# A change to a kernel

A Trainium2 kernel in Tile for eight cores. Each change is traced through the code before it is run; then its result is given, and at the end why.

## The inputs

From the reference program:

~~~python
D_MODEL = 1024
BATCH = 1
SEQ = 256
DEPTH = 2
HEAD_DIM = 64
ROT_DIM = HEAD_DIM // 4
ROPE_THETA = 500000.0
QBLOCK = 128
EPS = 1e-6
MLA_HEADS = 8
MLA_Q_RANK = 256
MLA_KV_RANK = 128
MLA_NOPE = 64
MLA_ROPE = 32
MLA_V = 64
DIL_GROUPS = ((128, 1), (512, 4), (2048, 16))
DIL_HEADS = 4
DSA_HEADS = 8
IDX_HEADS = 8
IDX_DIM = 64
TOPK_MAX = 256
IN_SIZES = (MLA_Q_RANK, MLA_KV_RANK, MLA_ROPE,
            3 * DIL_HEADS * HEAD_DIM, 3 * DIL_HEADS * HEAD_DIM, 3 * DIL_HEADS * HEAD_DIM,
            DSA_HEADS * HEAD_DIM, HEAD_DIM, HEAD_DIM, IDX_HEADS * IDX_DIM, IDX_DIM, IDX_HEADS)
C_IN = sum(IN_SIZES)
N_BRANCH = 3
N_GROUPS = 4
EXPERTS_PER_GROUP = 8
N_EXPERTS = N_GROUPS * EXPERTS_PER_GROUP
TOP_K_SUB = 2
D_EXPERT = 256
kernel_name = "hybrid_mla_dilated_dsa_hmoe_deepnorm"
F32 = jnp.float32
_drawn_inputs = setup_float32
def setup_float32(seed: int = 0) -> dict:
    key = jax.random.key(0)
    ks = jax.random.split(key, 24)
    L, D = DEPTH, D_MODEL
    beta = (8 * DEPTH) ** -0.25
    def nrm(k, shape, scale):
        return jax.random.normal(k, shape, F32) * scale
    return {
        "x": nrm(ks[0], (BATCH, SEQ, D), 1.0),
        "w_in": nrm(ks[1], (L, D, C_IN), D ** -0.5),
        "q_norm_g": 1.0 + nrm(ks[2], (L, MLA_Q_RANK), 0.01),
        "w_uq": nrm(ks[3], (L, MLA_Q_RANK, MLA_HEADS * (MLA_NOPE + MLA_ROPE)), MLA_Q_RANK ** -0.5),
        "kv_norm_g": 1.0 + nrm(ks[4], (L, MLA_KV_RANK), 0.01),
        "w_ukv": nrm(ks[5], (L, MLA_KV_RANK, MLA_HEADS * (MLA_NOPE + MLA_V)), MLA_KV_RANK ** -0.5),
        "w_gate": nrm(ks[6], (L, D, N_BRANCH * D), D ** -0.5),
        "b_gate": nrm(ks[7], (L, N_BRANCH * D), 0.01),
        "w_a": nrm(ks[8], (L, MLA_HEADS * MLA_V, D), beta * (MLA_HEADS * MLA_V) ** -0.5),
        "w_b": nrm(ks[9], (L, DIL_HEADS * HEAD_DIM, D), beta * (DIL_HEADS * HEAD_DIM) ** -0.5),
        "w_c": nrm(ks[10], (L, DSA_HEADS * HEAD_DIM, D), beta * (DSA_HEADS * HEAD_DIM) ** -0.5),
        "w_o": nrm(ks[11], (L, D, D), beta * D ** -0.5),
        "ln1_g": 1.0 + nrm(ks[12], (L, D), 0.01),
        "ln1_b": nrm(ks[13], (L, D), 0.01),
        "w_group": nrm(ks[14], (L, D, N_GROUPS), D ** -0.5),
        "b_group": nrm(ks[15], (L, N_GROUPS), 0.01),
        "w_sub": nrm(ks[16], (L, D, N_EXPERTS), D ** -0.5),
        "b_sub": nrm(ks[17], (L, N_EXPERTS), 0.01),
        "w1": nrm(ks[18], (L, N_EXPERTS, D, D_EXPERT), D ** -0.5),
        "w3": nrm(ks[19], (L, N_EXPERTS, D, D_EXPERT), D ** -0.5),
        "w2": nrm(ks[20], (L, N_EXPERTS, D_EXPERT, D), beta * D_EXPERT ** -0.5),
        "ln2_g": 1.0 + nrm(ks[21], (L, D), 0.01),
        "ln2_b": nrm(ks[22], (L, D), 0.01),
    }
def setup_float32(seed=0):
    import zlib
    import numpy as np
    out = dict(_drawn_inputs(seed))
    spreads = {}
    factors = {'q_norm_g': 8.0,
     'kv_norm_g': 8.0,
     'b_gate': 8.0,
     'ln1_g': 3.029,
     'ln1_b': 2.994,
     'b_group': 7.02,
     'b_sub': 8.0,
     'ln2_g': 3.394,
     'ln2_b': 3.534}
    for name, (base, spread) in spreads.items():
        noise = np.random.default_rng([zlib.crc32(name.encode()), seed]).standard_normal(out[name].shape)
        drawn = base * np.exp(spread * noise) if base else spread * noise
        out[name] = jnp.asarray(drawn.astype(out[name].dtype))
    for name, factor in factors.items():
        out[name] = (out[name] * factor).astype(out[name].dtype)
    return out
def setup_inputs():
    return {k: jnp.asarray(v).astype(jnp.bfloat16) for k, v in setup_float32(0).items()}
~~~

## The kernel

This version passes the check below. Parts that the changes do not touch are left out, as marked.

~~~python
import numpy as np
import ml_dtypes
from concourse import mybir
import concourse.bass as bass
from concourse.expressions import smin, smax
G = [list(range(8))]
AF = mybir.ActivationFunctionType
OP = mybir.AluOpType
AX = mybir.AxisListType
BF = mybir.dt.bfloat16
F16 = mybir.dt.float16
F32 = mybir.dt.float32
ALPHA = 4.0 ** 0.25
NEG = -1.0e30
SENT = -3.0e38
EPS = 1e-6
K = 1024
ORDER = """
P P J P P L M X J M G J M G G J M k4 M k2 M k8 V V M k2 D M k2 M k4 D M k4 D M k4 M k2 B B S k8 S k4 S k2 B
"""
CORES = ("core_a", "core_b", "hbm")
def input_shard_spec():
    return {
        "w_gate": (None, None, CORES),
        "b_gate": (None, CORES),
        "w1": (None, CORES, None, None),
        "w3": (None, CORES, None, None),
        "w2": (None, CORES, None, None),
    }
def rope_tables():
    t = np.arange(256, dtype=np.float64)
    inv_p = 500000.0 ** (-np.arange(0, 16, 2, dtype=np.float64) / 16)
    inv_m = 500000.0 ** (-np.arange(0, 32, 2, dtype=np.float64) / 32)
    ap = t[:, None] * inv_p[None]
    am = t[:, None] * inv_m[None]
    return np.cos(ap), np.sin(ap), np.cos(am), np.sin(am)
def build_tables():
    cp, sp, cm, sm = rope_tables()
    rope_units = set(range(36, 45))
    for g in range(3):
        rope_units |= set(range(12 * g, 12 * g + 8))
    itab = np.zeros((128, 2, 256))
    for p in range(128):
        d = p % 64
        f = d % 8
        itab[p, 0] = cp[:, f] if d < 16 else 1.0
        if d < 16:
            itab[p, 1] = -sp[:, f] if d < 8 else sp[:, f]
    tab = np.zeros((8, 128, 2, 3, 256), np.float64)
    tab[:, :, 0] = 1.0
    for u in rope_units:
        r, i, h = u // 6, (u % 6) // 2, u % 2
        tab[r, 64 * h:64 * h + 64, :, i] = itab[0:64]
# ... lines 54 to 81 left out
    for pp in range(128):
        dd = pp % 32
        f = dd % 16
        ctab[pp, 0] = cm[:, f]
        ctab[pp, 1] = -sm[:, f] if dd < 16 else sm[:, f]
    cols["ktab"] = ctab.reshape(128, 512)
    cols["krt"] = np.concatenate([ctab[0:32, 0], ctab[0:32, 1], np.zeros((64, 256))])
# ... lines 89 to 95 left out
def kernel(tc, ins, outs):
# ... lines 97 to 109 left out
    with es:
# ... lines 111 to 114 left out
        reg = es.enter_context(tc.sbuf_pool(name="reg", bufs=1))
        tmp = es.enter_context(tc.sbuf_pool(name="tmp", bufs=1))
        psp = es.enter_context(tc.psum_pool(name="psp", bufs=5))
        psa = es.enter_context(tc.psum_pool(name="psa", bufs=1))
        psw = es.enter_context(tc.psum_pool(name="psw", bufs=1))
        def ps(name, dt=F32, n=512):
            return psp.tile([128, n], dt, name=name, tag="mm")
        def ps2(name):
            return psa.tile([128, 1024], F32, name=name, tag="acc")
        xn = reg.tile([128, 2, 1024], BF, name="xn", offset=0)
        nc.sync.dma_start(out=xn[:], in_=ins["x"][0].rearrange("(a p) d -> p a d", p=128))
        cc = cst.tile([128, const_np.shape[1]], F16, name="cc")
        nc.sync.dma_start(out=cc[:], in_=d_const[:, :])
        def C(k):
            o, n = off[k]
            return cc[:, o:o + n]
        W = [dict(), dict()]
        def touch(dst, src):
            if src is not None:
                nc.gpsimd.tensor_copy(dst, src)
        def load_proj(l, gate=None):
            win = wp2.tile([128, 8, 384], BF, name="win")
            touch(win[0:1, 0, 0:1], gate)
            src = ins["w_in"][l].rearrange("(k p) c -> p k c", p=128)
            nc.sync.dma_start(out=win[:], in_=src[:, :, bass.ds(wstart, 384)])
            W[l]["win"] = win
        def load_idx(l, gate=None):
            wx = wp2.tile([128, 8, 584], BF, name="wx")
            touch(wx[0:1, 0, 0:1], gate)
            nc.sync.dma_start(out=wx[:], in_=ins["w_in"][l].rearrange("(k p) c -> p k c", p=128)[:, :, 3360:3944])
            W[l].update(wx=wx)
        def prep_idx(l):
            wx = W[l]["wx"]
            wik = wp2.tile([128, 8, 2, 64], BF, name="wik")
            for j in range(2):
                nc.gpsimd.tensor_copy(wik[:, :, j, :], wx[:, :, 512:576])
            W[l].update(wik=wik)
        def load_gate(l, gate=None):
            wg = wp2.tile([128, 8, 384], BF, name="wg")
            touch(wg[0:1, 0, 0:1], gate)
            nc.sync.dma_start(out=wg[:], in_=ins["w_gate"][l].rearrange("(k p) c -> p k c", p=128))
            W[l].update(wg=wg)
        def load_mla(l, gate=None):
            wl = wp2.tile([128, 8, 448], BF, name="wl")
            touch(wl[0:1, 0, 0:1], gate)
            nc.sync.dma_start(out=wl[:, :, 0:416], in_=ins["w_in"][l].rearrange("(k p) c -> p k c", p=128)[:, :, 0:416])
            wuq = wp1.tile([128, 2, 768], BF, name="wuq")
            touch(wuq[0:1, 0, 0:1], gate)
            nc.sync.dma_start(out=wuq[:], in_=ins["w_uq"][l].rearrange("(k p) c -> p k c", p=128))
            wukv = wp1.tile([128, 1024], BF, name="wukv")
            touch(wukv[0:1, 0:1], gate)
            nc.sync.dma_start(out=wukv[:], in_=ins["w_ukv"][l])
            W[l].update(wl=wl, wuq=wuq, wukv=wukv)
        def prep_mla(l):
            wl, wuq, wukv = (W[l][n_] for n_ in ("wl", "wuq", "wukv"))
            nc.gpsimd.tensor_copy(wl[:, :, 416:432], wl[:, :, 400:416])
            nc.gpsimd.tensor_copy(wl[:, :, 432:448], wl[:, :, 384:400])
            wkv = wp2.tile([128, 2, 8, 64], BF, name="wkv")
            wk = wukv[:].rearrange("p (h s d) -> p h s d", h=8, s=2)
            for j in range(2):
                nc.gpsimd.tensor_copy(wkv[:, j], wk[:, :, j, :])
            psX = ps("psX", BF, 1024)
            for m in range(4):
                nc.tensor.transpose(psX[:, m * 128:(m + 1) * 128], wkv[:, 0, 2 * m:2 * m + 2].rearrange("p h d -> p (h d)"), identb[:])
            wkT = wp2.tile([128, 4, 128], BF, name="wkT")
            nc.any.tensor_copy(wkT[:].rearrange("p m d -> p (m d)"), psX[:, 0:512])
            wqn = wp2.tile([128, 2, 8, 64], BF, name="wqn")
            wqr = wp2.tile([128, 2, 2, 8, 32], BF, name="wqr")
            wq = wuq[:].rearrange("p k (h d) -> p k h d", h=8)
            nc.gpsimd.tensor_copy(wqn[:], wq[:, :, :, 0:64])
            nc.gpsimd.tensor_copy(wqr[:, 0], wq[:, :, :, 64:96])
            nc.gpsimd.tensor_copy(wqr[:, 1, :, :, 0:16], wq[:, :, :, 80:96])
            nc.gpsimd.tensor_copy(wqr[:, 1, :, :, 16:32], wq[:, :, :, 64:80])
            W[l].update(wkv=wkv, wkT=wkT, wqn=wqn, wqr=wqr)
        def load_router(l, gate=None):
            wr = wp2.tile([128, 8, 36], BF, name="wr")
            br = wp2.tile([32, 36], BF, name="br")
            touch(wr[0:1, 0, 0:1], gate)
            touch(wr[0:1, 0, 4:5], gate)
            touch(br[0:1, 0:1], gate)
            touch(br[0:1, 4:5], gate)
            nc.sync.dma_start(out=wr[:, :, 0:4], in_=ins["w_group"][l].rearrange("(k p) c -> p k c", p=128))
            nc.sync.dma_start(out=wr[:, :, 4:36], in_=ins["w_sub"][l].rearrange("(k p) c -> p k c", p=128))
            nc.sync.dma_start(out=br[:, 0:4], in_=ins["b_group"][l:l + 1].to_broadcast([32, 4]))
            nc.sync.dma_start(out=br[:, 4:36], in_=ins["b_sub"][l:l + 1].to_broadcast([32, 32]))
            W[l].update(wr=wr, br=br)
        def load_out(l, gate=None):
            wabc = wp1.tile([128, 10, 1024], BF, name="wabc")
            wo = wp1.tile([128, 8, 1024], BF, name="wo")
            for k, (a, b) in {"w_a": (0, 4), "w_b": (4, 6), "w_c": (6, 10)}.items():
                touch(wabc[0:1, a, 0:1], gate)
                nc.sync.dma_start(out=wabc[:, a:b], in_=ins[k][l].rearrange("(k p) c -> p k c", p=128))
            for h in range(2):
                touch(wo[0:1, 4 * h, 0:1], gate)
                nc.sync.dma_start(out=wo[:, 4 * h:4 * h + 4], in_=ins["w_o"][l, 512 * h:512 * h + 512].rearrange("(k p) c -> p k c", p=128))
            W[l].update(wabc=wabc, wo=wo)
        def load_moe13(l, gate=None):
            w1 = wp1.tile([128, 4, 8, 256], BF, name="w1")
            w3 = wp1.tile([128, 4, 8, 256], BF, name="w3")
            for e in range(4):
                touch(w1[0:1, e, 0, 0:1], gate)
                touch(w3[0:1, e, 0, 0:1], gate)
                nc.sync.dma_start(out=w1[:, e], in_=ins["w1"][l, e].rearrange("(k p) c -> p k c", p=128))
                nc.sync.dma_start(out=w3[:, e], in_=ins["w3"][l, e].rearrange("(k p) c -> p k c", p=128))
            W[l].update(w1=w1, w3=w3)
        def load_moe2(l, gate=None):
            w2 = wp1.tile([128, 4, 2, 1024], BF, name="w2")
            for e in range(4):
                touch(w2[0:1, e, 0, 0:1], gate)
                nc.sync.dma_start(out=w2[:, e], in_=ins["w2"][l, e].rearrange("(k p) c -> p k c", p=128))
            W[l].update(w2=w2)
        identb = cst.tile([128, 128], BF, name="identb")
        nc.vector.tensor_copy(identb[:], C("ident"))
        load_proj(0)
        wz = cst.tile([128, 512], BF, name="wz")
        nc.vector.memset(wz[:], 0.0)
        rt = cst.tile([128, 2, 3, 256], F16, name="rt")
        nc.sync.dma_start(out=rt[:], in_=d_tab[bass.ds(pid128, 128)].rearrange("p (a i t) -> p a i t", a=2, i=3))
        load_idx(0)
        load_gate(0)
        load_mla(0)
        mk = cst.tile([128, 4, 256], BF, name="mk")
        nc.sync.dma_start(out=mk[:], in_=d_mask[bass.ds(pid128, 128)].rearrange("p (a t) -> p a t", a=4))
        eye = cst.tile([128, 128], F32, name="eye")
        nc.sync.dma_start(out=eye[:], in_=d_eye[:, :])
        load_router(0)
        vb = cst.tile([128, 128], BF, name="vb")
        nc.vector.memset(vb[:], 0.0)
        nc.gpsimd.dma_start(out=vb[64:70, :], in_=ins["b_gate"][:, :].flatten().rearrange("(a p) -> a p", p=128))
        nc.gpsimd.dma_start(out=vb[70:74, :], in_=ins["q_norm_g"][:, :].flatten().rearrange("(a p) -> a p", p=128))
        nc.gpsimd.dma_start(out=vb[74:76, :], in_=ins["kv_norm_g"][:, :])
        for j, k in enumerate(("ln1_g", "ln1_b", "ln2_g", "ln2_b")):
            nc.gpsimd.dma_start(out=vb[16 * j:16 * j + 16, :], in_=ins[k][:, :].flatten().rearrange("(a p) -> a p", p=128))
        onesD = cst.tile([128, 3, 128], F32, name="onesD")
        nc.vector.memset(onesD[:, 0], 1.0 / 1024)
        nc.vector.memset(onesD[:, 1], 1.0 / 256)
        nc.vector.memset(onesD[:, 2], 1.0 / 128)
        ones32 = cst.tile([32, 128], F16, name="ones32")
        nc.vector.memset(ones32[:], 1.0)
        QBd = cst.tile([128, 3, 256], F16, name="QBd")
        QBc = cst.tile([128, 2, 128], F16, name="QBc")
        QBi = cst.tile([128, 2, 128], F16, name="QBi")
        QBq = cst.tile([128, 2, 4, 2, 32], F16, name="QBq")
        rep = cst.tile([64, 128], F32, name="rep")
        nc.vector.tensor_scalar(rep[:], C("delta")[0:64], 0.0, None, OP.is_gt)
        for t_ in (QBd, QBc, QBi, QBq):
            nc.gpsimd.memset(t_[:], 0.0)
        xg = act.tile([128, 8, 8, 32], F16, name="xg")
        for a in range(2):
            xps = ps("xps", BF, 1024)
            for t in range(8):
                nc.tensor.transpose(xps[:, t * 128:(t + 1) * 128], xn[:, a, t * 128:(t + 1) * 128], identb[:])
            for r in range(4):
                nc.vector.tensor_copy(
                    xg[:, 4 * a + r], xps[:].rearrange("p (t r c) -> p r t c", t=8, r=4)[:, r])
        x16 = act.tile([128, 8, 32], F16, name="x16")
        nc.vector.tensor_copy(x16[:].rearrange("p t c -> p (t c)"), xg[:].rearrange("p r t c -> p (r t c)")[:, bass.ds(pid * 256, 256)])
        ax = act.tile([128, 8, 32], F32, name="ax")
        nc.vector.tensor_scalar(ax[:].rearrange("p t c -> p (t c)"),
                                xg[:].rearrange("p r t c -> p r (t c)")[:, bass.ds(pid, 1), :].squeeze(1) if False else
                                xg[:].rearrange("p r t c -> p (r t c)")[:, bass.ds(pid * 256, 256)],
                                ALPHA, None, OP.mult)
        vps = ps("vps", BF, 1024)
        nc.tensor.transpose(vps[:, 0:128], vb[:], identb[:])
        pv = cst.tile([128, 128], F32, name="pv")
        nc.vector.tensor_copy(pv[:], vps[:, 0:128])
        hb = cst.tile([128, 6], F32, name="hb")
        nc.vector.tensor_scalar(hb[:], pv[:, 64:70], 0.5, None, OP.mult)
        def bcast(o, i, how, pat):
            with tc.collective(replica_groups=G, shared_outs=[o], sems=1) as c:
                inc = c.remote_dma_broadcast_einops(o, i, remote_sem=c.sems[0], **{how: pat})
                c.wait_inc(c.sems[0], inc, acquire=[o])
        def gather_x(x16):
            xg_ = act.tile([128, 8, 8, 32], F16, name="xg")
            bcast(xg_[:].rearrange("p r t c -> p r (t c)"), x16[:].rearrange("p t c -> p (t c)"),
                  "repeat", "R p f -> S p R f")
            return xg_
        I32 = mybir.dt.int32
        def rsqrt(v, n, name):
            y = tmp.tile([128, n], F32, name="rsy" + name)
            t = tmp.tile([128, n], F32, name="rst" + name)
            nc.vector.tensor_scalar(t[:].bitcast(I32), v.bitcast(I32), 1, None, OP.logical_shift_right)
            nc.vector.tensor_scalar(y[:].bitcast(I32), t[:].bitcast(I32), -1.0, float(0x5F3759DF), OP.mult, OP.add)
            for _ in range(2):
                nc.vector.scalar_tensor_tensor(t[:], y[:], -0.5, v, OP.mult, OP.mult)
                nc.vector.tensor_mul(t[:], t[:], y[:])
                nc.vector.scalar_tensor_tensor(y[:], t[:], 1.5, y[:], OP.add, OP.mult)
            return y
        def layer_norm(rr, goff, boff, l):
            nc.scalar.activation(rr[:, 1], rr[:, 0], AF.Square)
            red = tmp.tile([128, 2, 32], F32, name="red")
            for j in range(2):
                nc.vector.tensor_reduce(red[:, j], rr[:, j].rearrange("p t c -> p c t"), AX.X, OP.add)
            sp_ = ps("lnps")
            nc.tensor.matmul(sp_[:, 0:64], lhsT=onesD[:, 0], rhs=red[:].rearrange("p a c -> p (a c)"), start=True, stop=True)
            mu = tmp.tile([128, 32], F32, name="mu")
            nc.vector.tensor_copy(mu[:], sp_[:, 0:32])
            msq = tmp.tile([128, 32], F32, name="msq")
            nc.vector.tensor_mul(msq[:], mu[:], mu[:])
            var = tmp.tile([128, 32], F32, name="var")
            nc.vector.scalar_tensor_tensor(var[:], sp_[:, 32:64], EPS, msq[:], OP.add, OP.subtract)
            rstd = rsqrt(var[:], 32, "l")
            xc = reg.tile([128, 8, 32], F32, name="xc", offset=25 * K)
            nc.gpsimd.tensor_sub(xc[:], rr[:, 0], mu[:].unsqueeze(1).to_broadcast([128, 8, 32]))
            nc.gpsimd.tensor_mul(xc[:], xc[:], pv[:, goff + 8 * l:goff + 8 * l + 8].unsqueeze(2).to_broadcast([128, 8, 32]))
            nc.vector.tensor_mul(xc[:], xc[:], rstd[:].unsqueeze(1).to_broadcast([128, 8, 32]))
            bb = pv[:, boff + 8 * l:boff + 8 * l + 8].unsqueeze(2).to_broadcast([128, 8, 32])
            x16 = act.tile([128, 8, 32], F16, name="x16")
            nc.vector.tensor_add(x16[:], xc[:], bb)
            xo = act.tile([128, 8, 32], F32, name="xo")
            nc.vector.tensor_add(xo[:], xc[:], bb)
            ax_ = act.tile([128, 8, 32], F32, name="ax")
            nc.scalar.mul(ax_[:], xo[:], ALPHA)
            return x16, xo, ax_
        def softmax2(psS, name, dt=F16):
            nm = tmp.tile([128, 2], F32, name="nm" + name, tag="nm")
            nc.vector.tensor_reduce(nm[:], psS, AX.X, OP.max, negate=True)
            P = reg.tile([128, 2, 256], dt, name="P" + name, offset=20 * K if name == "a" else 24 * K)
            sm = tmp.tile([128, 2], F32, name="sm" + name, tag="sm")
            for q in range(2):
                nc.scalar.activation(P[:, q], psS[:, q], AF.Exp, bias=nm[:, q:q + 1], accum_out=sm[:, q:q + 1])
            rs = tmp.tile([128, 2], F32, name="rs" + name, tag="rs")
            nc.vector.reciprocal(rs[:], sm[:])
            for q in range(2):
                nc.vector.tensor_scalar(P[:, q], P[:, q], rs[:, q:q + 1], None, OP.mult)
            return P
        def transposed(P, name, dt=F16):
            psT = ps("psT" + name, dt, 512)
            idn = C("ident") if dt == F16 else eye[:]
            for q in range(2):
                for k in range(2):
                    nc.tensor.transpose(psT[:, (2 * q + k) * 128:(2 * q + k + 1) * 128], P[:, q, k * 128:(k + 1) * 128], idn)
            PT = reg.tile([128, 2, 2, 128], dt, name="PT" + name, offset=22 * K if name == "a" else 25 * K)
            nc.scalar.copy(PT[:].rearrange("p q k c -> p (q k c)"), psT[:, 0:512])
            return PT
        warm = psw.tile([128, 512], F32, name="warm")
        def keep(n):
            for _ in range(n):
                nc.tensor.matmul(warm[:], lhsT=identb[:], rhs=wz[:], start=True, stop=True)
        own = bass.ds(pid32, 32)
        hs = [slice(0, 64), slice(64, 128)]
        def input_proj(l, xg, x16):
            win = W[l]["win"]
            P4 = act.tile([128, 3, 256], F16, name="P4")
            A = []
            for a, n in ((0, 2), (2, 1)):
# ... lines 361 to 366 left out
                A16 = reg.tile([128, n * 256], F16, name="A16", offset=(16 + a) * K)
# ... lines 368 to 370 left out
            for (a, n), A16 in zip(((0, 2), (2, 1)), A):
                pr = ps("prot")
                nc.tensor.matmul(pr[:, 0:n * 256], lhsT=C("rot"), rhs=A16[:], start=True, stop=True)
                tt1 = reg.tile([128, n * 256], F16, name="tt1", offset=(17 + a) * K)
                tt2 = reg.tile([128, n * 256], F16, name="tt2", offset=(20 + a // 2) * K)
# ... lines 376 to 378 left out
                if a:
                    PA = reg.tile([128, 8, 3, 256], F16, name="PA", offset=0)
# ... lines 381 to 384 left out
        def gates(l, xg):
            wg = W[l]["wg"]
            Gs = act.tile([128, 8, 3, 32], F32, name="Gs")
# ... lines 388 to 396 left out
            GT = act.tile([128, 8, 3, 32], F32, name="GT")
# ... lines 398 to 400 left out
        def indexer(l, xg, x16):
            wx, wik = W[l]["wx"], W[l]["wik"]
            psJ = ps("psJ")
            for k in range(8):
                nc.tensor.matmul(psJ[:, 0:256].rearrange("p (r c) -> p r c", r=8), lhsT=wik[:, k].rearrange("p a d -> p (a d)"),
                                 rhs=xg[:, :, k, :], start=(k == 0), stop=(k == 7))
            for m in range(4):
                for k in range(8):
                    nc.tensor.matmul(psJ[:, 256 + 32 * m:288 + 32 * m], lhsT=wx[:, k, 128 * m:128 * m + 128], rhs=x16[:, k],
                                     start=(k == 0), stop=(k == 7))
            for k in range(8):
                nc.tensor.matmul(psJ[0:8, 384:416], lhsT=wx[:, k, 576:584], rhs=x16[:, k], start=(k == 0), stop=(k == 7))
            J16 = tmp.tile([128, 384], F16, name="J16")
            nc.scalar.copy(J16[:], psJ[:, 0:384])
            iw8 = tmp.tile([8, 32], F16, name="iw8")
            nc.scalar.copy(iw8[:], psJ[0:8, 384:416])
            yield
            psJr = ps("psJr")
            nc.tensor.matmul(psJr[:, 0:384], lhsT=C("rot"), rhs=J16[:], start=True, stop=True)
            it = C("itab").rearrange("p (a t) -> p a t", a=2)
            J1 = reg.tile([128, 384], F16, name="J1", offset=22 * K)
            J2 = reg.tile([128, 384], F16, name="J2", offset=23 * K)
            for j, (o, i) in enumerate(((J1, J16[:]), (J2, psJr[:, 0:384]))):
                nc.vector.tensor_mul(o[:, 0:256], i[:, 0:256], it[:, j])
                nc.vector.tensor_mul(o[:, 256:384].rearrange("p (m c) -> p m c", m=4), i[:, 256:384].rearrange("p (m c) -> p m c", m=4),
                                     it[:, j, own].unsqueeze(1).to_broadcast([128, 4, 32]))
            ik = tmp.tile([128, 256], F16, name="ik")
            nc.vector.tensor_add(ik[:], J1[:, 0:256], J2[:, 0:256])
            for h in range(2):
                nc.vector.tensor_add(QBi[hs[h]].rearrange("p q (m b c) -> p (q m) b c", m=2, b=2)[:, :, h, :],
                                     J1[hs[h], 256:384].rearrange("p (m c) -> p m c", m=4), J2[hs[h], 256:384].rearrange("p (m c) -> p m c", m=4))
            yield
            psI = ps("psI")
            for q in range(2):
                nc.tensor.matmul(psI[:, q * 256:(q + 1) * 256], lhsT=QBi[:, q], rhs=ik[:], start=True, stop=True)
            rel = reg.tile([128, 2, 256], F32, name="rel", offset=16 * K)
            nc.scalar.activation(rel[:].rearrange("p q t -> p (q t)"), psI[:], AF.Relu)
            psW = ps("psW")
            for q in range(2):
                nc.tensor.matmul(psW[:, q * 128:(q + 1) * 128].rearrange("p (h c) -> p h c", h=4), lhsT=C("e8")[0:8, q * 128:(q + 1) * 128],
                                 rhs=iw8[:].unsqueeze(1).to_broadcast([8, 4, 32]), start=True, stop=True)
            iW = tmp.tile([128, 2, 128], F32, name="iW")
            nc.vector.tensor_mul(iW[:], psW[:, 0:256].rearrange("p (q c) -> p q c", q=2),
                                 C("delta").unsqueeze(1).to_broadcast([128, 2, 128]))
            yield
            psS = ps("psS")
            for q in range(2):
                nc.tensor.matmul(psS[:, 0:256], lhsT=iW[:, q], rhs=rel[:, q], start=(q == 0), stop=(q == 1))
            sc = tmp.tile([128, 256], F32, name="sc")
            nc.vector.tensor_add(sc[:], psS[:, 0:256], mk[:, 0])
            m8 = tmp.tile([128, 8], F32, name="m8")
            for it in range(8):
                nc.vector.max(m8[:], sc[:])
                nc.vector.match_replace(sc[:], m8[:], sc[:], SENT)
            sb = tmp.tile([128, 256], BF, name="sb")
            nc.vector.tensor_scalar(sb[:], sc[:], -2.0e38, NEG, OP.is_gt, OP.mult)
            R["sb"] = sb
            yield
        def split(psO, o0, n, OH):
            v = psO[:, 0:n * 64].rearrange("p (m b c) -> p m b c", b=2, c=32)
            for h in range(2):
                nc.scalar.copy(OH[hs[h], 0, o0:o0 + n], v[hs[h], :, h, :])
                nc.vector.tensor_sub(OH[hs[h], 1, o0:o0 + n], v[hs[h], :, h, :], OH[hs[h], 0, o0:o0 + n])
        def mla(l, xg, x16, OH):
            wl = W[l]["wl"]
            psN = ps("psN")
            for k in range(8):
                nc.tensor.matmul(psN[:, 0:256].rearrange("p (r c) -> p r c", r=8), lhsT=wl[:, k, 256:384], rhs=xg[:, :, k, :], start=(k == 0), stop=(k == 7))
            for i in range(2):
                for k in range(8):
                    nc.tensor.matmul(psN[:, 256 + 32 * i:288 + 32 * i], lhsT=wl[:, k, 128 * i:128 * i + 128], rhs=x16[:, k], start=(k == 0), stop=(k == 7))
            lat = reg.tile([128, 320], F32, name="lat", offset=12 * K)
            nc.scalar.copy(lat[:], psN[:, 0:320])
            sq = reg.tile([128, 320], F32, name="sq", offset=26 * K)
# ... lines 475 to 477 left out
            for k in range(8):
                nc.tensor.matmul(psR[0:64, 0:256].rearrange("p (r c) -> p r c", r=8), lhsT=wl[:, k, 384:448], rhs=xg[:, :, k, :], start=(k == 0), stop=(k == 7))
            kr2 = reg.tile([64, 256], F32, name="kr2", offset=13 * K + 256)
            nc.vector.tensor_mul(kr2[:], psR[0:64, 0:256], C("krt")[0:64])
# ... lines 482 to 487 left out
            vk = tmp.tile([128, 34], F32, name="vk")
# ... lines 489 to 494 left out
            kr = reg.tile([128, 256], F32, name="kr", offset=14 * K + 256)
# ... lines 496 to 500 left out
            nq = reg.tile([128, 64], F32, name="nq", offset=15 * K + 256)
# ... lines 502 to 504 left out
            nh = tmp.tile([128, 2, 64], F16, name="nh")
            nc.scalar.copy(nh[:, 0], nq[:])
            nc.vector.tensor_sub(nh[:, 1], nq[:], nh[:, 0])
            ck = tmp.tile([128, 256], F32, name="ck")
# ... lines 509 to 512 left out
            def qmm(o, w):
                n = 0
                for k in range(2):
                    for j in range(2):
                        nc.tensor.matmul(o, lhsT=w[:, k].rearrange("p h d -> p (h d)"), rhs=nh[:, j, 32 * k:32 * k + 32], start=(n == 0), stop=(n == 3))
                        n += 1
# ... lines 519 to 533 left out
            QA = reg.tile([128, 256], F32, name="QA", offset=19 * K)
            nc.scalar.mul(QA[:], psQA[:, 0:256], sca)
            q1 = tmp.tile([128, 2, 2, 32], F32, name="q1")
# ... lines 537 to 539 left out
            QR = reg.tile([128, 2, 4, 32], F32, name="QR", offset=18 * K)
# ... lines 541 to 555 left out
            ckT = tmp.tile([128, 2, 128], F32, name="ckT")
# ... lines 557 to 564 left out
            ol = tmp.tile([128, 2, 256], F16, name="ol")
# ... lines 566 to 575 left out
        def values():
            pa = R["pa"]
            vd = act.tile([128, 2, 7, 128], F16, name="vd")
# ... lines 579 to 588 left out
        def dilated(OH):
            pa = R["pa"]
            dq = pa[:, 0:18].rearrange("p (g s) t -> p g s t", g=3)
            for h in range(2):
                for g in range(3):
                    nc.gpsimd.tensor_scalar(QBd[hs[h], g].rearrange("p (b c) -> p b c", c=32)[:, h::6, :],
                                            dq[hs[h], g, 0:2, own], 0.125, None, OP.mult)
            psD = ps2("psD")
# ... lines 597 to 601 left out
            nmd = tmp.tile([128, 1], F32, name="nmd")
            nc.vector.tensor_reduce(nmd[:], psD[:, 0:768], AX.X, OP.max, negate=True)
            Pd = reg.tile([128, 768], F16, name="Pd", offset=27 * K + 512)
            smd = tmp.tile([128, 1], F32, name="smd")
            nc.scalar.activation(Pd[:], psD[:, 0:768], AF.Exp, bias=nmd[:], accum_out=smd[:])
            rsd = tmp.tile([128, 1], F32, name="rsd")
# ... lines 608 to 613 left out
            PTd = reg.tile([128, 6, 128], F16, name="PTd", offset=29 * K)
# ... lines 615 to 624 left out
        def sparse(OH):
            pa = R["pa"]
            ckd = tmp.tile([128, 256], F16, name="ckd")
            for h in range(2):
                nc.gpsimd.tensor_scalar(QBc[hs[h]].rearrange("p q (m b c) -> p (q m) b c", m=2, b=2)[:, :, h, :],
                                        pa[hs[h], 18:22, own], 0.125, None, OP.mult)
                nc.scalar.copy(ckd[hs[h]], pa[0:64, 22, :])
# ... lines 632 to 648 left out
        def branches(l, OH):
# ... lines 650 to 652 left out
            m3 = reg.tile([128, 3, 256], F32, name="m3", offset=16 * K)
# ... lines 654 to 665 left out
        PE = mybir.EngineType.PE
        with tc.manual_schedule(engines={PE}):
            R = {}
            for l in range(2):
                prep_idx(l)
                OH = act.tile([128, 2, 10, 32], F16, name="OH")
                gens = dict(P=input_proj(l, xg, x16), J=indexer(l, xg, x16), M=mla(l, xg, x16, OH), G=gates(l, xg),
                            V=values(), D=dilated(OH), S=sparse(OH), B=branches(l, OH))
                def loads():
                    load_out(l, R["pa0"])
                    load_moe13(l, R["pa0"])
                    if l == 1:
                        load_moe2(l, R["pa0"])
                for step in ORDER.split():
                    if step == "L":
                        loads()
                    elif step == "X":
                        prep_mla(l)
                    elif step[0] == "k":
                        keep(int(step[1:]))
                    else:
                        next(gens[step], None)
                wr32 = wp2.tile([128, 8, 36], F32, name="wr32")
                nc.gpsimd.tensor_copy(wr32[:], W[l]["wr"][:])
                wo, m3 = W[l]["wo"], R["m3"]
                mT = reg.tile([128, 2, 8, 32], F16, name="mT", offset=19 * K)
                nc.scalar.copy(mT[:, 0].rearrange("p t c -> p (t c)"), m3[:, 0])
                nc.vector.tensor_sub(mT[:, 1].rearrange("p t c -> p (t c)"), m3[:, 0], mT[:, 0].rearrange("p t c -> p (t c)"))
                psM = ps("psM")
                for t in range(8):
                    for k in range(8):
                        for j in range(2):
                            nc.tensor.matmul(psM[:, t * 32:(t + 1) * 32], lhsT=wo[:, k, t * 128:(t + 1) * 128], rhs=mT[:, j, k],
                                             start=(k == 0 and j == 0), stop=(k == 7 and j == 1))
                rr = reg.tile([128, 2, 8, 32], F32, name="rr", offset=23 * K)
                nc.vector.scalar_tensor_tensor(rr[:, 0], psM[:, 0:256].rearrange("p (t c) -> p t c", t=8), 0.5, ax[:], OP.mult, OP.add)
                x16, xo, ax = layer_norm(rr, 0, 16, l)
                xg = gather_x(x16)
                wr, br = wr32, W[l]["br"]
                psL = ps("psL")
                for k in range(8):
                    nc.tensor.matmul(psL[0:32, 0:36], lhsT=xo[:, k], rhs=wr[:, k], start=(k == 0), stop=(k == 7))
                w1, w3 = W[l]["w1"], W[l]["w3"]
                hT = reg.tile([128, 8, 256], F16, name="hT", offset=0)
                def experts(e0, e1):
                    for e in range(e0, e1):
                        for f in range(2):
                            ph = ps("ph")
                            for j, w in enumerate((w1, w3)):
                                for k in range(8):
                                    nc.tensor.matmul(ph[:, j * 256:(j + 1) * 256].rearrange("p (r c) -> p r c", r=8),
                                                     lhsT=w[:, e, k, f * 128:(f + 1) * 128], rhs=xg[:, :, k, :], start=(k == 0), stop=(k == 7))
                            tha = reg.tile([128, 256], F16, name="tha", offset=26 * K + 512 * f)
                            nc.scalar.activation(tha[:], ph[:, 0:256], AF.Tanh, scale=0.5)
                            u = reg.tile([128, 256], F32, name="u", offset=27 * K + 1024 * f)
                            nc.vector.scalar_tensor_tensor(u[:], tha[:], 1.0, ph[:, 0:256], OP.add, OP.mult)
                            nc.vector.tensor_mul(hT[:, 2 * e + f], u[:], ph[:, 256:512])
                lg = tmp.tile([32, 36], F32, name="lg")
                nc.vector.tensor_add(lg[:], psL[0:32, 0:36], br[:])
                gm = tmp.tile([32, 1], F32, name="gm")
                nc.vector.tensor_reduce(gm[:], lg[:, 0:4], AX.X, OP.max)
                gd = tmp.tile([32, 4], F32, name="gd")
                nc.vector.tensor_scalar(gd[:], lg[:, 0:4], gm[:], None, OP.subtract)
                gn = tmp.tile([32, 4], F32, name="gn")
                nc.vector.tensor_scalar(gn[:], gd[:], 0.0, NEG, OP.is_lt, OP.mult)
                sub = tmp.tile([32, 32], F32, name="sub")
                nc.vector.tensor_add(sub[:].rearrange("p (g e) -> p g e", g=4), lg[:, 4:36].rearrange("p (g e) -> p g e", g=4),
                                     gn[:].unsqueeze(2).to_broadcast([32, 4, 8]))
                ge = tmp.tile([32, 4], F32, name="ge")
                gs = tmp.tile([32, 1], F32, name="gs")
                nc.scalar.activation(ge[:], gd[:], AF.Exp, accum_out=gs[:])
                s8 = tmp.tile([32, 8], F32, name="s8")
                nc.vector.max(s8[:], sub[:])
                dv = tmp.tile([32, 1], F32, name="dv")
                nc.vector.tensor_sub(dv[:], s8[:, 0:1], s8[:, 1:2])
                gp = tmp.tile([32, 1], F32, name="gp")
                nc.vector.reciprocal(gp[:], gs[:])
                th = tmp.tile([32, 1], F32, name="th")
                nc.scalar.activation(th[:], dv[:], AF.Tanh, scale=0.5)
                wt = tmp.tile([32, 2], F32, name="wt")
# ... lines 746 to 748 left out
                c1 = tmp.tile([32, 32], F32, name="c1")
                nc.vector.tensor_scalar(c1[:], sub[:], s8[:, 0:1], wt[:, 0:1], OP.is_equal, OP.mult)
                c2 = tmp.tile([32, 32], F32, name="c2")
                nc.vector.tensor_scalar(c2[:], sub[:], s8[:, 1:2], wt[:, 1:2], OP.is_equal, OP.mult)
                c3 = tmp.tile([32, 32], F16, name="c3")
                nc.vector.tensor_add(c3[:], c1[:], c2[:])
                cd = reg.tile([32, 32, 32], F16, name="cd", offset=20 * K)
# ... lines 756 to 758 left out
                cs = reg.tile([128, 8, 128], F16, name="cs", offset=12 * K)
                for h in range(2):
                    nc.tensor.matmul(psE[:, h * 512:(h + 1) * 512], lhsT=ones32[:], rhs=cd[:, 16 * h:16 * h + 16].rearrange("p e c -> p (e c)"), start=True, stop=True)
                    nc.scalar.copy(cs[:, 4 * h:4 * h + 4].rearrange("p s f -> p (s f)"), psE[:, h * 512:(h + 1) * 512])
                cwr = reg.tile([128, 8, 4, 32], F16, name="cwr", offset=14 * K)
                bcast(cwr[:].rearrange("p r e c -> p r (e c)"), cs[:], "rearrange", "R p S f -> S p R f")
                cw0 = cwr[0:1, 0, 0, 0:1]
                if l == 0:
                    load_moe2(0, cw0)
                    load_proj(1, cw0)
                    load_idx(1, cw0)
                    load_gate(1, cw0)
                    load_mla(1, cw0)
                    load_router(1, cw0)
                experts(1, 4)
                w2 = W[l]["w2"]
                for e in range(4):
                    for f in range(2):
                        v = hT[:, 2 * e + f].rearrange("p (r c) -> p r c", r=8)
                        nc.gpsimd.tensor_mul(v, v, cwr[:, :, e, :])
                Y = reg.tile([128, 8, 8, 32], F16, name="Y", offset=4 * K)
                for t2 in range(4):
                    py = ps("py")
                    for t in range(2):
                        for ef in range(8):
                            nc.tensor.matmul(py[:, t * 256:(t + 1) * 256], lhsT=w2[:, ef // 2, ef % 2, (2 * t2 + t) * 128:(2 * t2 + t + 1) * 128],
                                             rhs=hT[:, ef], start=(ef == 0), stop=(ef == 7))
                    for t in range(2):
                        nc.any.tensor_copy(Y[:, :, 2 * t2 + t, :], py[:, t * 256:(t + 1) * 256].rearrange("p (s c) -> p s c", s=8))
                YR = reg.tile([128, 8, 256], F16, name="YR", offset=8 * K)
                bcast(YR[:], Y[:].rearrange("p s t c -> p s (t c)"), "rearrange", "R p S f -> S p R f")
                psF = ps("psF")
                for r in range(8):
                    nc.tensor.matmul(psF[:, 0:256], lhsT=C("ident"), rhs=YR[:, r], start=(r == 0), stop=(r == 7))
                rr = reg.tile([128, 2, 8, 32], F32, name="rr", offset=23 * K)
                nc.vector.tensor_add(rr[:, 0], psF[:, 0:256].rearrange("p (t c) -> p t c", t=8), ax[:])
                x16, xo, ax = layer_norm(rr, 32, 48, l)
                if l == 0:
                    xg = gather_x(x16)
        psZ = ps2("psZ")
        for t in range(8):
            nc.tensor.transpose(psZ[0:32, t * 128:(t + 1) * 128], xo[:, t], eye[:])
        ob = act.tile([32, 1024], BF, name="ob")
        for h in range(2):
            nc.any.tensor_copy(ob[:, h * 512:(h + 1) * 512], psZ[0:32, h * 512:(h + 1) * 512])
        OB = reg.tile([32, 8, 1024], BF, name="OB", offset=0)
        bcast(OB[:], ob[:], "repeat", "R p f -> S p R f")
        nc.sync.dma_start(out=out[0].rearrange("(r p) d -> p r d", p=32), in_=OB[:])
~~~

## The check

Each version is built for the chip and then run in the instruction-level simulator with its race detector on. The run must end, and the outputs must be finite and agree with the reference within bounds. A version can fail by a data race, a semaphore race, a deadlock, NaN or inf, wrong values, a read of memory that it has not written, or a refusal by the build. The simulator fills memory that was never written with NaN and refuses most reads of bytes that still belong to an earlier tile. Tile gives a tile its slot at its first write; tiles of one tag take their slots in the order in which the code first writes them, while other ready work may be reordered; a deadlock over slots is found when the kernel is built. The race detector takes semaphore waits and drains, with what follows from them, as order. Queue order serves between TensorE's matmuls and transposes, except in the row-tile case below; on another engine it does not order a compute instruction's write after an earlier compute instruction's read, whatever the distance. It also counts as data races, when nothing orders them, two engines on one PSUM bank and 32-partition quadrant, reads included; two matmuls from different row tiles of one tiling mode into one bank and quadrant; and two Pool instructions in which different Q7 cores both read or both write the same 16 partitions, the cores being counted from each operand's start partition. A wait on an engine's compute instruction covers its earlier compute instructions. Most reads of SBUF or PSUM bytes last written under another tensor's name are refused, padding included.

## Change 1, to the kernel above

~~~diff
--- before.py
+++ after.py
@@ -16,7 +16,7 @@
 EPS = 1e-6
 K = 1024
 ORDER = """
-P P J P P L M X J M G J M G G J M k4 M k2 M k8 V V M k2 D M k2 M k4 D M k4 D M k4 M k2 B B S k8 S k4 S k2 B
+J M J P J M M P J P P L M G M G X M G M k2 M M V V D k2 M D M S D k2 M S k1 M B B S B
 """
 CORES = ("core_a", "core_b", "hbm")
 def input_shard_spec():
@@ -149,6 +149,9 @@
             for j in range(2):
                 nc.gpsimd.tensor_copy(wik[:, :, j, :], wx[:, :, 512:576])
             W[l].update(wik=wik)
+            wl = W[l]["wl"]
+            nc.gpsimd.tensor_copy(wl[:, :, 416:432], wl[:, :, 400:416])
+            nc.gpsimd.tensor_copy(wl[:, :, 432:448], wl[:, :, 384:400])
         def load_gate(l, gate=None):
             wg = wp2.tile([128, 8, 384], BF, name="wg")
             touch(wg[0:1, 0, 0:1], gate)
@@ -167,8 +170,6 @@
             W[l].update(wl=wl, wuq=wuq, wukv=wukv)
         def prep_mla(l):
             wl, wuq, wukv = (W[l][n_] for n_ in ("wl", "wuq", "wukv"))
-            nc.gpsimd.tensor_copy(wl[:, :, 416:432], wl[:, :, 400:416])
-            nc.gpsimd.tensor_copy(wl[:, :, 432:448], wl[:, :, 384:400])
             wkv = wp2.tile([128, 2, 8, 64], BF, name="wkv")
             wk = wukv[:].rearrange("p (h s d) -> p h s d", h=8, s=2)
             for j in range(2):
@@ -225,14 +226,14 @@
             W[l].update(w2=w2)
         identb = cst.tile([128, 128], BF, name="identb")
         nc.vector.tensor_copy(identb[:], C("ident"))
-        load_proj(0)
+        load_idx(0)
         wz = cst.tile([128, 512], BF, name="wz")
         nc.vector.memset(wz[:], 0.0)
+        load_proj(0)
         rt = cst.tile([128, 2, 3, 256], F16, name="rt")
         nc.sync.dma_start(out=rt[:], in_=d_tab[bass.ds(pid128, 128)].rearrange("p (a i t) -> p a i t", a=2, i=3))
-        load_idx(0)
+        load_mla(0)
         load_gate(0)
-        load_mla(0)
         mk = cst.tile([128, 4, 256], BF, name="mk")
         nc.sync.dma_start(out=mk[:], in_=d_mask[bass.ds(pid128, 128)].rearrange("p (a t) -> p a t", a=4))
         eye = cst.tile([128, 128], F32, name="eye")
@@ -300,13 +301,15 @@
                 nc.vector.tensor_mul(t[:], t[:], y[:])
                 nc.vector.scalar_tensor_tensor(y[:], t[:], 1.5, y[:], OP.add, OP.mult)
             return y
-        def layer_norm(rr, goff, boff, l):
+        def layer_norm(rr, goff, boff, l, after):
             nc.scalar.activation(rr[:, 1], rr[:, 0], AF.Square)
             red = tmp.tile([128, 2, 32], F32, name="red")
             for j in range(2):
                 nc.vector.tensor_reduce(red[:, j], rr[:, j].rearrange("p t c -> p c t"), AX.X, OP.add)
+            keep(6)
             sp_ = ps("lnps")
             nc.tensor.matmul(sp_[:, 0:64], lhsT=onesD[:, 0], rhs=red[:].rearrange("p a c -> p (a c)"), start=True, stop=True)
+            keep(after)
             mu = tmp.tile([128, 32], F32, name="mu")
             nc.vector.tensor_copy(mu[:], sp_[:, 0:32])
             msq = tmp.tile([128, 32], F32, name="msq")
@@ -433,7 +436,7 @@
             psI = ps("psI")
             for q in range(2):
                 nc.tensor.matmul(psI[:, q * 256:(q + 1) * 256], lhsT=QBi[:, q], rhs=ik[:], start=True, stop=True)
-            rel = reg.tile([128, 2, 256], F32, name="rel", offset=16 * K)
+            rel = reg.tile([128, 2, 256], F32, name="rel", offset=24 * K)
             nc.scalar.activation(rel[:].rearrange("p q t -> p (q t)"), psI[:], AF.Relu)
             psW = ps("psW")
             for q in range(2):
@@ -699,12 +702,13 @@
                                              start=(k == 0 and j == 0), stop=(k == 7 and j == 1))
                 rr = reg.tile([128, 2, 8, 32], F32, name="rr", offset=23 * K)
                 nc.vector.scalar_tensor_tensor(rr[:, 0], psM[:, 0:256].rearrange("p (t c) -> p t c", t=8), 0.5, ax[:], OP.mult, OP.add)
-                x16, xo, ax = layer_norm(rr, 0, 16, l)
+                x16, xo, ax = layer_norm(rr, 0, 16, l, 16)
                 xg = gather_x(x16)
                 wr, br = wr32, W[l]["br"]
                 psL = ps("psL")
                 for k in range(8):
                     nc.tensor.matmul(psL[0:32, 0:36], lhsT=xo[:, k], rhs=wr[:, k], start=(k == 0), stop=(k == 7))
+                keep(3)
                 w1, w3 = W[l]["w1"], W[l]["w3"]
                 hT = reg.tile([128, 8, 256], F16, name="hT", offset=0)
                 def experts(e0, e1):
@@ -792,7 +796,7 @@
                     nc.tensor.matmul(psF[:, 0:256], lhsT=C("ident"), rhs=YR[:, r], start=(r == 0), stop=(r == 7))
                 rr = reg.tile([128, 2, 8, 32], F32, name="rr", offset=23 * K)
                 nc.vector.tensor_add(rr[:, 0], psF[:, 0:256].rearrange("p (t c) -> p t c", t=8), ax[:])
-                x16, xo, ax = layer_norm(rr, 32, 48, l)
+                x16, xo, ax = layer_norm(rr, 32, 48, l, 22 if l == 0 else 0)
                 if l == 0:
                     xg = gather_x(x16)
         psZ = ps2("psZ")
~~~

### Trace

1. Hunks in order.
 - `ORDER` is rewritten, so the PE order of J, M, P, L, G, X, V, D, S and B stages changes, and there are fewer `keep` matmuls.
 - `prep_idx` gains two Pool copies into `wl[:, :, 416:448]`, and `prep_mla` loses them.
 - The layer 0 loads are reordered: idx, proj, mla, gate.
 - `layer_norm` takes `after` and calls `keep(6)` and `keep(after)`, which touch the `warm` bank.
 - `rel` moves from offset 16K to 24K.
 - The call sites pass 16, and 22 or 0. `keep(3)` follows psL.

2. Stage counts. Old order: P 4, J 4, G 3, M 12, V 2, D 3, S 3, B 3.
 New order: P 4, J 4, G 3, V 2, D 3, S 3, B 3. M stands after J, J, M, L, G, X, G, k2, M, `D k2`, D, `D k2`, `S k1`, which is 13.
 Each is called as `next(gens[step], None)`, so a thirteenth call on a finished generator returns None. No stage is dropped.

3. Values passed between stages.
 - `loads()` reads `R["pa0"]`. The new prefix is `J M J P J M M P J P P L`, so all four P calls precede L, as before.
 - V, D and S read `R["pa"]`, again after P4.
 - `R["sb"]` is set in the fourth J, well ahead of the first S.
 - B runs after M13, D3 and two of the three S calls. The old order ran B B before any S, so B's first two stages needed nothing from S. The third S still precedes the third B.

4. X now comes after M5, where it used to follow M1. Do M2 to M5 need `prep_mla` results?
 The printed early mla reads `wl[:, k, 256:384]`, `wl[:, k, 128*i...]` and, for psR, `wl[:, k, 384:448]`. Columns 416:448 are what the moved copies fill.
 `wkT`, `wqn`, `wqr` and `wkv` belong to the query part (`qmm`) and later. The lines holding the yields and the lookups in mla are left out, so the stage of the first `qmm` cannot be fixed. This stays a residual risk.

5. Are the moved copies in time and legal?
 `prep_idx(0)` runs after `load_mla(0)` has stored `W[0]["wl"]`. `prep_idx(1)` runs after `load_mla(1, cw0)` in layer 0. The key therefore exists.
 The copies read 400:416 and 384:400, both written by the DMA of columns 0:416. They write 416:432 and 432:448, which are disjoint from the sources. Both operands are SBUF and start at partition 0, so each Q7 core keeps its own 16 partitions.
 psR in M2 or later reads them under the name `wl`, written earlier in code, so the tracked dependency covers it.

6. `rel` is 2·256·4 = 2048 bytes, now 24K to 26K. Why would 16K fail?
 In the new order P1 writes `A16` at 16K to 17K, J3 writes `rel`, and P3 still reads `A16`. The move takes `rel` off those bytes.
 Who lives in 24K to 26K between J3 and J4? The stages there are M2, M3 and P2.
 - M's early tiles are `lat` 12K to 13.25K, `kr2` 13.25K to 14.25K, `kr` 14.25K to 15.25K, `nq` 15.25K to 15.5K and `sq` 26K to 27.25K. `sq` starts exactly where `rel` ends.
 - P has `A16` at 16K and 18K, `tt1` at 17K and 19K, and `tt2` at 20K and 21K.
 None overlaps.
 - `J1` at 22K and `J2` at 23K end by 23.75K and are consumed within the second J.

7. Later users of 24K to 26K: the sparse `P` (24K, 1 KiB) and `PT` (25K, 1 KiB) come from the first S on, after J4 has read `rel`. `rr` (23K to 25K) and `xc` (25K to 26K) follow the branches.
 In layer 1, J3 writes `rel` after the last reads of layer 0's `rr` and `xc` in code, so ordinary releases order it.

8. The other offsets under the new interleaving.
 - `QR` 18K to 19K and `QA` 19K to 20K overlap `A16` and `tt1` of a=2. Those end in P4, before M4. If `QR` or `QA` came before P4 there would be trouble, but only M1 to M3 run before P4, and both tiles need the `prep_mla` weights.
 - The mla softmax tiles at 20K to 24K overlap `tt2`, `J1` and `J2`, all finished by P4.
 - S1 and S2 now run between M stages. Their tiles at 24K to 26K miss mla's 20K to 24K. `Pd` at 27.5K to 29K and `PTd` at 29K to 30.5K miss both.
 - `m3` 16K to 19K overlaps `QR`, and B starts after M13.
 - `PA` is 12288 bytes at 0 and ends exactly at `lat`.

9. Shared tmp tags. `nm`, `sm` and `rs` serve both softmaxes with one buffer. `softmax2` has no yield, so each set is written and read before the other stage starts. The interleaving cannot split it.

10. PSUM slots: five for `mm`, two banks for `acc`, one for `warm`, eight in all. Could an open `mm` tile held across a yield exhaust the slots?
 In J, psJ, psJr, psI, psW and psS are each read out in their own stage by ScalarE or VectorE, and these reads wait for no later PE work. `transposed` likewise closes its tile. For M, G, P, S and B the holding lines are partly left out. S and D now share time with M, but nothing printed holds more than one or two tiles, so no cycle is visible.

11. Added `keep` calls. `keep` is defined after `layer_norm` but before its first call, so the name resolves. `warm` is written only by TensorE and has no reader. The Trainium skill's tensor engine page says matmuls start and complete in program order, so rewriting the bank is harmless. `wz` and `identb` are never rewritten. No other engine touches that bank, so the collision warning on the PSUM page does not bite. `sp_` is a separate bank, and `keep(after)` stands after its only matmul.

12. The load reorder changes only DMA issue order for layer 0. Each tile still has its own name, and `prep_idx` comes after all of them. The collectives keep their relative order.

13. Weighing. No printed line gives a fault. The riskiest new access is `rel` at 24K to 26K with mla and input_proj stages in flight, closed by `sq` starting at 26K and by S coming after J4. What remains are hidden yields: a `prep_mla` name used in M2 to M5, or an `mm` slot cycle found at the build. The forecast is a pass.

Verdict before the run: it passes the check (chance of passing: 77 in 100).

### Result

The version passed the check.

## Why change 1 passed

A near version deadlocked:

~~~text
concourse.bass_interp.DeadlockException: Deadlock detected!
Tile rel_346 (needed by I-347, InstActivation from kernel.py::439) is waiting for a slot of tag 'offset=16384 bytes=2048 bufs=1 align_bytes=32' of pool 'reg' (bufs=1); live tiles on the bytes of that tag's free slots: A16_341.
If tiles on the same bytes must be live at the same time, give one of them other bytes, for example with offset= or a larger ring window.
Core 0, ins I-394, InstMatmult from kernel.py::450 deadlocked waiting for instruction I-347, InstActivation from kernel.py::439 to complete in instruction I-394
[cut]
~~~

From that version to this one:

~~~diff
--- before.py
+++ after.py
@@ -150,4 +150,7 @@
                 nc.gpsimd.tensor_copy(wik[:, :, j, :], wx[:, :, 512:576])
             W[l].update(wik=wik)
+            wl = W[l]["wl"]
+            nc.gpsimd.tensor_copy(wl[:, :, 416:432], wl[:, :, 400:416])
+            nc.gpsimd.tensor_copy(wl[:, :, 432:448], wl[:, :, 384:400])
         def load_gate(l, gate=None):
             wg = wp2.tile([128, 8, 384], BF, name="wg")
@@ -168,6 +171,4 @@
         def prep_mla(l):
             wl, wuq, wukv = (W[l][n_] for n_ in ("wl", "wuq", "wukv"))
-            nc.gpsimd.tensor_copy(wl[:, :, 416:432], wl[:, :, 400:416])
-            nc.gpsimd.tensor_copy(wl[:, :, 432:448], wl[:, :, 384:400])
             wkv = wp2.tile([128, 2, 8, 64], BF, name="wkv")
             wk = wukv[:].rearrange("p (h s d) -> p h s d", h=8, s=2)
@@ -436,5 +437,5 @@
             for q in range(2):
                 nc.tensor.matmul(psI[:, q * 256:(q + 1) * 256], lhsT=QBi[:, q], rhs=ik[:], start=True, stop=True)
-            rel = reg.tile([128, 2, 256], F32, name="rel", offset=16 * K)
+            rel = reg.tile([128, 2, 256], F32, name="rel", offset=24 * K)
             nc.scalar.activation(rel[:].rearrange("p q t -> p (q t)"), psI[:], AF.Relu)
             psW = ps("psW")
~~~

The change could most easily have broken at the bytes of `rel`. The new `ORDER` begins `J M J P J M M P J P P`, so the third J, which first writes `rel`, comes after the first P and before the third.

The near version kept `rel` at 16K, and its message names `A16_341` as the live tile on those bytes (`offset=16384 bytes=2048`). `rel` therefore waited for `A16` to be released. `A16` is read by the matmul `rhs=A16[:]` into `prot`, so it cannot be released before that matmul has run. The yields of P are left out, but the deadlock fits that matmul in the third P or later: PE runs under `manual_schedule`, and the fourth J's matmul with `rhs=rel[:, q]` then stands ahead of it. The message shows it as I-394 waiting for the activation I-347, which waits for the slot. Each waits on the other.

The deciding rule comes from the message: tiles live together need different bytes. `offset=24 * K` supplies them. `rel` takes 24K to 26K, where no printed tile is live between the third and fourth J, and `sq` starts at 26K.

In the earlier passing kernel 16K was safe, because all four P steps stood before the J that writes `rel`.

The two moved Pool copies answer another need. psR reads `wl[:, k, 384:448]`, likely before the new X. No shown run tests that. Tile finds the deadlock while building, so nothing reaches a chip.

The trace in hindsight. The forecast was right. Step 6 decided it: `A16` is written in the first P and still awaits a read when `rel` is written, and `rel` at 24K meets no printed live tile. It named the byte overlap but not the PE cycle, in which the fourth J's matmul stands before the third P's.

Steps 4, 5, 8 and 10 leaned on left-out lines of mla for the stages of psR, `qmm`, `QR` and the open `mm` tiles. Step 6 did so for the P stages. The pass settles for the simulator the doubts about hidden yields before X and about an `mm` slot cycle.

To carry over. When an in-order PE stage list is interleaved anew, check for each fixed-offset tile whether an older tile on its bytes still awaits a PE read that now stands behind a matmul needing the new tile.
